# A change to a kernel

A Trainium2 kernel in Tile. Each change is traced through the code before it is run; then its result is given, and at the end why.

## The inputs

From the reference program:

~~~python
D_MODEL = 4096
BATCH = 1
SEQ = 256
DEPTH = 1
N_META = 16
ATTN_HEADS = 16
HEAD_DIM = 128
D_ATTN = ATTN_HEADS * HEAD_DIM
D_CONV = D_MODEL - D_ATTN
CONV_GROUPS = 16
CONV_WIDTH = 3
D_MIX = D_ATTN + D_CONV
D_IN = 4 * D_ATTN + 4 * D_CONV
Q_BLOCK = 128
EPS = 1e-6
kernel_name = "hymba_stickbreak_shortconv_hybrid"
_drawn_inputs = setup_inputs
def setup_inputs(seed: int = 0) -> dict:
    key = jax.random.key(seed)
    ks = jax.random.split(key, 10)
    f32 = jnp.float32
    x = jax.random.normal(ks[0], (BATCH, SEQ, D_MODEL), f32)
    meta_tokens = jax.random.normal(ks[1], (N_META, D_MODEL), f32)
    norm_g = 1.0 + 0.01 * jax.random.normal(ks[2], (DEPTH, D_MODEL), f32)
    w_in = jax.random.normal(ks[3], (DEPTH, D_MODEL, D_IN), f32) * (D_MODEL ** -0.5)
    conv_w = jax.random.normal(ks[4], (DEPTH, CONV_WIDTH, D_CONV), f32) * (CONV_WIDTH ** -0.5)
    attn_norm_g = 1.0 + 0.01 * jax.random.normal(ks[5], (DEPTH, D_ATTN), f32)
    conv_norm_g = 1.0 + 0.01 * jax.random.normal(ks[6], (DEPTH, D_CONV), f32)
    w_out = jax.random.normal(ks[7], (DEPTH, D_MIX, D_MODEL), f32) * (D_MIX ** -0.5)
    final_norm_g = 1.0 + 0.01 * jax.random.normal(ks[8], (D_MODEL,), f32)
    return {"x": x, "meta_tokens": meta_tokens, "norm_g": norm_g, "w_in": w_in,
            "conv_w": conv_w, "attn_norm_g": attn_norm_g, "conv_norm_g": conv_norm_g,
            "w_out": w_out, "final_norm_g": final_norm_g}
def setup_inputs(seed=0):
    import zlib
    import numpy as np
    out = dict(_drawn_inputs(seed))
    spreads = {}
    factors = {'norm_g': 4.176, 'attn_norm_g': 8.0, 'conv_norm_g': 8.0, 'final_norm_g': 5.659}
    for name, (base, spread) in spreads.items():
        noise = np.random.default_rng([zlib.crc32(name.encode()), seed]).standard_normal(out[name].shape)
        drawn = base * np.exp(spread * noise) if base else spread * noise
        out[name] = __import__('jax').numpy.asarray(drawn.astype(out[name].dtype))
    for name, factor in factors.items():
        out[name] = (out[name] * factor).astype(out[name].dtype)
    return out
~~~

## The kernel

This version passes the check below. Parts that the changes do not touch are left out, as marked.

~~~python
import math
from contextlib import ExitStack
import concourse.bass as bass
import concourse.tile as tile
from concourse import mybir
from concourse._compat import with_exitstack
F32 = mybir.dt.float32
F32R = mybir.dt.float32r
I32 = mybir.dt.int32
AF = mybir.ActivationFunctionType
ALU = mybir.AluOpType
AX = mybir.AxisListType
P = 128
D = 4096
KC = D // P
SEQ = 256
META = 16
L = SEQ + META
XROW = 320
HEADS = 16
UNITS = 32
UNITS_PER = 16
GROUPS = 8
EPS = 1e-6
ZW = 416
NEG = -1.0e30
SEED = float(0x5F1FFFF9)
NA = 2.38924456
NB = 0.703952253
RS = -0.375 * NB
WARM = 10
LOADS, SPLITS, RING = 8, 5, 6
HELD = (1, 4, 7, 10, 13)
LENT = (2, 5, 8, 11, 14, 15, 6, 3, 9)
SJ = (2, 1, 5, 4, 8, 11, 7, 14, 15, 10, 6, 13, 3, 9)
OUT_ORDER = (0, 1, 2, 3, 8, 4, 9, 5, 10, 6, 11, 7, 12, 13, 14, 15)
OUT_FIRST = (0, 1, 2, 3, 4, 5, 6, 7, 8, 9, 14, 10, 15, 11, 12, 13)
OUT_SJ = (8, 9, 10, 11, 12, 13)
MIXED = {(0, "A"): 1, (1, "B"): 2, (3, "A"): 3, (5, "B"): 4, (7, "B"): 5, (11, "A"): 6}
def hwid(g):
    return 384 if g == GROUPS + 3 else 512
def sevens(g):
    return OUT_SJ[1:4] if g == GROUPS else OUT_SJ if g > GROUPS else SJ if g else ()
def seven(g, j):
    return j in sevens(g)
def in_pieces():
    out, zone = [], []
    def pair(g, j):
        for q in "ABTU" if seven(g, j) else "AB":
            out.append((q, g, j))
    def block(u, b, kcs):
        for kc in kcs:
            out.append(("p", (u, b), kc))
    def blocks_of(g, pairs):
        return [(2 * g + u, b, kcs) for u, b in pairs for kcs in ((0, 1), (2, 3))]
    first = ((0, 0), (0, 1), (0, 2), (0, 3), (1, 0), (1, 1), (1, 2))
    last = ((1, 3),)
    for g in range(GROUPS):
        plain = [j for j in range(KC // 2) if not seven(g, j)]
        left = blocks_of(g - 1, last) if g else []
        for n, j in enumerate(plain):
            if left:
                block(*left.pop(0))
            pair(g, j)
            if g == 0 and 4 <= j < 13:
                out.append(("x", j - 4))
        zone += [("R", g)] * (len(out) - len(zone))
        todo = blocks_of(g, first)
        for j in sevens(g):
            pair(g, j)
            block(*todo.pop(0))
        for t in todo:
            block(*t)
        zone += [("S", g)] * (len(out) - len(zone))
    for i, t in enumerate(blocks_of(GROUPS - 1, last)):
        block(*t)
        if i:
            out.append(("m", 0))
    zone += [("Z", GROUPS - 1)] * (len(out) - len(zone))
    return out, zone
G0, CW0, AG0, CG0, NPAR = 0, 32, 80, 96, 112
@with_exitstack
def kernel_body(ctx, tc, xt, xin, xm, par, fg, w1, w2, out):
    nc = tc.nc
    const = ctx.enter_context(tc.tile_pool(name="const", bufs=1))
    wk = ctx.enter_context(tc.tile_pool(name="wk", bufs=1))
    wp = ctx.enter_context(tc.tile_pool(name="wp", bufs=4))
    wp.tile([P, 56], F32, name="pad_w", bufs=1)
    wk.tile([P, 32], F32, name="pad_wk")
    pp = ctx.enter_context(tc.tile_pool(name="pp", bufs=1, space=bass.MemoryType.PSUM))
    dp = ctx.enter_context(tc.tile_pool(name="dp", bufs=1, space=bass.MemoryType.DRAM))
    turn = [0]
    free = [[4, 5, 6, 7]]
    hd = {}
    def bank(nm, i=None):
        if i is None:
            i = free[0][turn[0] % len(free[0])]
            turn[0] += 1
        return pp.tile([P, 512], F32, tag=f"b{i}", name=nm)
    ones = wk.tile([P, P], F32, tag="zl0", name="ones")
    nc.vector.memset(ones, 1.0 / P)
    warm = bank("warm")
    for _ in range(WARM):
        nc.tensor.matmul(out=warm[:, :P], lhsT=ones, rhs=ones, start=True, stop=True)
    pt = const.tile([P, NPAR], F32, name="pt")
    nc.sync.dma_start(out=pt, in_=par)
    pieces, zone = in_pieces()
    ends, fin, top = {}, {}, {}
    for i, p in enumerate(pieces):
        if p[0] == "p":
            ends[p[1]] = i
        elif p[0] in "ABTU":
            top[p[1]] = i
        if p[0] == "p" and zone[i][0] == "S":
            fin[p[1][0] // 2] = i
    n1 = len(pieces)
    for g in range(GROUPS, GROUPS + 4):
        for at_, j in enumerate(OUT_ORDER if g > GROUPS else OUT_FIRST):
            for q in "ABTU" if seven(g, j) else "AB":
                pieces.append((q, g, j))
                if g == GROUPS and (at_, q) in MIXED:
                    pieces.append(("m", MIXED[at_, q]))
        fin[g] = len(pieces) - 1
    for kc in range(8):
        pieces.append(("o", 8, kc))
    n = len(pieces)
    real = [i for i, p in enumerate(pieces) if p[0] in "ABTUpo"]
    nth = {i: sum(k < i for k in real) for i in range(n)}
    where, c1, c2 = {}, 0, 0
    for i, p in enumerate(pieces):
        if p[0] in "pAB" and i < n1:
            where[i] = w1[c1]
            c1 += 1
        elif p[0] in "ABo":
            where[i] = w2[c2]
            c2 += 1
    sumd = {j: dp.tile([P, 2, 4, P], F32, name=f"sumd{j}") for j in LENT}
    mixd = [dp.tile([P, 4, SEQ], F32, name=f"mixd{g}") for g in range(GROUPS - 1)]
    ident = const.tile([P, P], F32, name="ident")
    nc.vector.memset(ident, 0.0)
    nc.gpsimd.affine_select(out=ident, in_=ident, pattern=[[-1, P]], compare_op=ALU.not_equal, fill=1.0,
                            base=0, channel_multiplier=1)
    eight = const.tile([P, META], F32, name="eight")
    nc.vector.memset(eight, 1.0)
    nc.gpsimd.affine_select(out=eight, in_=eight, pattern=[[-8, META]], compare_op=ALU.is_ge, fill=0.0,
                            base=0, channel_multiplier=1)
    nc.gpsimd.affine_select(out=eight, in_=eight, pattern=[[8, META]], compare_op=ALU.is_ge, fill=0.0,
                            base=7, channel_multiplier=-1)
    at = const.tile([P, 4 * P], F32, name="at")
    nc.vector.memset(at[:, :P], 0.0)
    a3 = const.tile([META, P], F32, name="a3")
    nc.vector.memset(a3, 0.0)
    zmask = const.tile([P, L], F32, name="zmask")
    nc.vector.memset(zmask, 0.0)
    nc.gpsimd.affine_select(out=zmask[:, L - P:], in_=zmask[:, L - P:], pattern=[[-1, P]],
                            compare_op=ALU.is_gt, fill=NEG, base=0, channel_multiplier=1)
    one = const.tile([P, 1], F32, name="one")
    nc.vector.memset(one, 1.0)
    half = const.tile([P, 1], F32, name="half")
    nc.vector.memset(half, 0.5)
    rstd = const.tile([P, L], F32, name="rstd")
    rt = const.tile([P, 2], F32, name="rt")
    rq = const.tile([P, 2], F32, name="rq")
    rt2 = const.tile([P, 2], F32, name="rt2")
    fac = const.tile([P, 8], F32, name="fac")
    sq9 = const.tile([P, 9], F32, name="sq9")
# ... lines 167 to 179 left out
    def small(nm):
        return [wk.tile([P, 8], F32, tag=f"sm{i}", name=f"{nm}{i}") for i in range(3)]
    xctx = ExitStack()
    xp = xctx.enter_context(tc.tile_pool(name="xp", bufs=1, side="right"))
    xs = [xp.tile([P, 4, 2, XROW], F32R, name=f"xs{j}") for j in range(8)]
    xp.tile([P, 40], F32, name="pad_x")
    sctx = ExitStack()
    sp = sctx.enter_context(tc.tile_pool(name="sp", bufs=1))
    S = {j: sp.tile([P, 2, 4, P], F32R, name=f"sum{j}") for j in HELD}
    xr = {}
    def load_x(j, parts=1):
        t = wk.tile([P, 2, L], F32, tag="cb0" if j % 2 else "cq", name=f"xr{j}")
        for i in range(parts):
            c = slice(2 * i // parts, 2 * (i + 1) // parts)
            nc.sync.dma_start(out=t[:, c, :], in_=xt[:, 2 * j + c.start:2 * j + c.stop, :])
        xr[j] = t
    def prep_x(j, parts=1):
        t = xr.pop(j)
        x = xs[j // 2][:, 2 * (j % 2):2 * (j % 2) + 2, :, :L]
        for i in range(2):
            g = pt[:, G0 + 2 * j + i:G0 + 2 * j + i + 1]
            if i or parts == 2:
                nc.vector.tensor_scalar(out=t[:, i, :], in0=t[:, i, :], scalar1=g, scalar2=None, op0=ALU.mult)
            else:
# ... lines 204 to 212 left out
    def lent(j):
        return sp.tile([P, 2, 4, P], F32R, tag="lent", name=f"lent{j}", bufs=2)
    def late_sums(j):
        x = xs[j // 2][:, 2 * (j % 2):2 * (j % 2) + 2, :, META:L].bitcast(F32)
        t = wk.tile([P, 2, SEQ], F32, tag="cb1", name=f"xt{j}")
        nc.vector.tensor_tensor(out=t, in0=x[:, :, 0], in1=x[:, :, 1], op=ALU.add)
        d = lent(j)
        f = raw_sums(t, j)
        yield 2
        nc.scalar.copy(out=d[:, 0], in_=f)
        yield 1
        nc.vector.tensor_tensor(out=d[:, 1], in0=f, in1=d[:, 0].bitcast(F32), op=ALU.subtract)
        yield 1
        nc.sync.dma_start(out=sumd[j], in_=d.bitcast(F32))
    def kept_sums(d, t, j):
        f = raw_sums(t, f"o{j}")
        yield 2
        nc.scalar.copy(out=d[:, 0], in_=f)
        yield 1
        nc.vector.tensor_tensor(out=d[:, 1], in0=f, in1=d[:, 0].bitcast(F32), op=ALU.subtract)
    def raw_sums(t, j):
        a11, a21 = t[:, 0, :P], t[:, 0, P:]
        a12, a22 = t[:, 1, :P], t[:, 1, P:]
        f = wk.tile([P, 4, P], F32, tag="u2", name=f"sf{j}", bufs=2)
        v = nc.gpsimd
        v.tensor_tensor(out=f[:, 0, :], in0=a21, in1=a22, op=ALU.subtract)
        v.tensor_tensor(out=f[:, 2, :], in0=a11, in1=a21, op=ALU.subtract)
        v.tensor_tensor(out=f[:, 1, :], in0=f[:, 0, :], in1=a11, op=ALU.subtract)
        v.tensor_tensor(out=f[:, 3, :], in0=a12, in1=f[:, 1, :], op=ALU.add)
        return f
    def token_sums(dst, t, j):
        f = raw_sums(t, j)
        nc.scalar.copy(out=dst[:, 0], in_=f)
        nc.vector.tensor_tensor(out=dst[:, 1], in0=f, in1=dst[:, 0].bitcast(F32), op=ALU.subtract)
    mixh, mixl = [], []
    def open_mix(g0):
        if g0 == 0:
            sctx.close()
        mixp = ctx.enter_context(tc.tile_pool(name=f"mixp{g0}", bufs=1))
        mixh.extend(mixp.tile([P, 4, SEQ], F32R, name=f"mixh{g}") for g in range(g0, g0 + 4))
        mixl.extend(mixp.tile([P, 4, SEQ], F32R, name=f"mixl{g}") for g in range(g0, g0 + 4))
    raws, splits, S2 = {}, {}, {}
    def load(i):
        p = pieces[i]
        if p[0] in "TU":
            return
        if p[:2] == ("A", 0) and p[2] > 0:
            load_x(p[2])
        if p[0] == "A" and 0 < p[1] < GROUPS and p[2] in LENT and seven(*p[1:]):
            S[p[2]] = lent(p[2])
            nc.sync.dma_start(out=S[p[2]].bitcast(F32), in_=sumd[p[2]])
        t = wp.tile([P, 1024], F32, tag="raw", name=f"raw{i}", bufs=5)
        raws[i] = t
        if p[0] == "x":
            if p[1] < 8:
                r, c = divmod(p[1], 4)
                nc.sync.dma_start(out=t, in_=xin[r * P:(r + 1) * P, c * 1024:(c + 1) * 1024])
            else:
                nc.sync.dma_start(out=t[:, :512], in_=xm)
        elif p[0] == "m":
            nc.sync.dma_start(out=t.rearrange("p (a b) -> p a b", a=4), in_=mixd[p[1]])
        elif i < 2:
            for h in range(2):
                nc.sync.dma_start(out=t[:, 512 * h:512 * h + 512], in_=where[i][:, 512 * h:512 * h + 512])
                if i == 0 and h == 0:
                    nc.sync.dma_start(out=xr[0][:, 1:, :], in_=xt[:, 1:2, :])
        else:
            w = 2 * hwid(p[1]) if p[0] in "AB" else 1024
            nc.sync.dma_start(out=t[:, :w], in_=where[i][:, :w])
    sums = {}
    def split(i):
        p = pieces[i]
        if p[:2] == ("A", 0):
            prep_x(p[2], 2 if p[2] == 0 else 1)
        parts = 2 if i < 2 else 1
        if p[0] == "x":
            t = raws.pop(i)
            w = 1024 if p[1] < 8 else 512
            nc.scalar.activation(out=t[:, :w], in_=t[:, :w], func=AF.Square, accum_out=sq9[:, p[1]:p[1] + 1])
            return
        if p[0] == "m":
            t = raws.pop(i).rearrange("p (a b) -> p a b", a=4)
            h, lo = mixh[p[1]], mixl[p[1]]
            nc.scalar.copy(out=h, in_=t)
            for q in range(2):
                j = 2 * p[1] + q
                if j in OUT_SJ:
                    if j < 12:
                        S2[j] = fgs["pool"].tile([P, 2, 4, P], F32R, tag=f"keep{j - 8}", name=f"osum{j}")
                    else:
                        S2[j] = wk.tile([P, 2, 4, P], F32R, tag="cq" if j == 12 else "cb0", name=f"osum{j}")
                    later(now[0], kept_sums, S2[j], t[:, 2 * q:2 * q + 2], j)
            return lambda: nc.vector.tensor_tensor(out=lo, in0=t, in1=h.bitcast(F32), op=ALU.subtract)
        t = sums.pop(p) if p[0] in "TU" else raws.pop(i)
        two = p[0] in "AB" and seven(p[1], p[2])
        hw = hwid(p[1]) if p[0] in "ABTU" else 512
        w = hw if two and p[0] == "B" else 2 * hw
        if n - 8 <= i < n - RING:
            h, lo = (fgs["pool"].tile([P, 1024], F32R, tag=f"keep{2 * (i - n + 8) + q}", name=f"keep{i}_{q}")
                     for q in range(2))
        else:
            h = wp.tile([P, 1024], F32R, tag="wh", name=f"wh{i}", bufs=RING)
            lo = wp.tile([P, 1024], F32R, tag="wl", name=f"wl{i}", bufs=RING)
        splits[i] = (h, lo)
        def low(c):
            nc.vector.tensor_tensor(out=lo[:, c], in0=t[:, c], in1=h[:, c].bitcast(F32), op=ALU.subtract)
        for q in range(parts):
            c = slice(q * w // parts, (q + 1) * w // parts)
            nc.scalar.copy(out=h[:, c], in_=t[:, c])
            if parts == 2:
                low(c)
        if parts == 2:
            return
        if two and p[0] == "A":
            sums[p] = t
        elif two:
            s = wp.tile([P, 1024], F32, tag="tt", name=f"t{i}", bufs=1)
            sums[("T",) + p[1:]], sums[("U",) + p[1:]] = s, t
        def rest():
            if not two or p[0] == "A":
                low(slice(0, w))
                return
            a = sums.pop(("A",) + p[1:])
            c1, c2 = slice(0, hw), slice(hw, 2 * hw)
            nc.vector.tensor_tensor(out=s[:, :2 * hw].rearrange("p (a b) -> p a b", a=2),
                                    in0=a[:, :2 * hw].rearrange("p (a b) -> p a b", a=2),
                                    in1=t[:, c2].unsqueeze(1).broadcast_to([P, 2, hw]), op=ALU.add)
            nc.vector.tensor_tensor(out=t[:, c2], in0=a[:, c2], in1=s[:, c1], op=ALU.add)
            low(c1)
            nc.vector.tensor_tensor(out=t[:, c1], in0=t[:, c1], in1=t[:, c2], op=ALU.add)
        return rest
    psum = {}
    def mm_k(ps, b, k, h, lo):
        x = xs[k // 4][:, k % 4, :, :L]
        s = 0 if b < 2 else META - 2
        o = ps[:, s:L]
        nc.tensor.matmul(out=o, lhsT=h, rhs=x[:, 0, s:], start=k == 0, stop=False)
        nc.tensor.matmul(out=o, lhsT=h, rhs=x[:, 1, s:], start=False, stop=False)
        nc.tensor.matmul(out=o, lhsT=lo, rhs=x[:, 0, s:], start=False, stop=k == KC - 1)
    def mm_p(key, j, a, h, lo):
        o = psum[key][:, :hwid(key[0])]
        last = left[key] == 1
        nc.tensor.matmul(out=o, lhsT=a[1], rhs=h, start=key not in begun, stop=False)
        begun.add(key)
        nc.tensor.matmul(out=o, lhsT=a[0], rhs=h, start=False, stop=False)
        nc.tensor.matmul(out=o, lhsT=a[0], rhs=lo, start=False, stop=last)
        left[key] -= 1
    begun, left = set(), {}
    D11, D12, D21, D22, P1, P5, P7, P6 = range(8)
    USES = {"A": (P1, D12), "B": (D11,), "T": (P5, P7), "U": (D21, P6)}
    def works(i):
        _, g, j = pieces[i]
        lo_, hi_ = slice(0, hwid(g)), slice(hwid(g), 2 * hwid(g))
        def a(t, kk):
            k = 2 * j + kk
            if g >= GROUPS:
                return [m[k // 4][:, k % 4, t * P:(t + 1) * P] for m in (mixh, mixl)]
            return [xs[k // 4][:, k % 4, q, META + t * P:META + (t + 1) * P] for q in range(2)]
        if not seven(g, j):
            return {"A": ((D11, a(0, 0), lo_), (D21, a(1, 0), lo_), (D12, a(0, 1), hi_), (D22, a(1, 1), hi_)),
                    "B": ((D11, a(0, 1), lo_), (D21, a(1, 1), lo_), (D12, a(0, 0), hi_), (D22, a(1, 0), hi_))}
        def s(q):
            t = (S2 if g >= GROUPS else S)[j]
            return [t[:, 0, q - 1], t[:, 1, q - 1]]
        return {"A": ((P1, a(0, 0), lo_), (D12, s(4), hi_)), "B": ((D11, a(0, 1), lo_),),
                "T": ((P5, s(1), lo_), (P7, s(3), hi_)), "U": ((D21, a(1, 1), lo_), (P6, s(2), hi_))}
    for q, g, j in (p for p in pieces if p[0] in "ABTU"):
        for o in USES[q] if seven(g, j) else (D11, D21, D12, D22):
            left[g, o] = left.get((g, o), 0) + 1
    def mm_in(i):
        p = pieces[i]
        if p[0] in "xm":
            return
        wh, wl = splits.pop(i)
        if p[0] == "p":
            _, (u, b), kc = p
            if kc == 0:
                psum[u, b, "p"] = bank(f"mm{u}_{b}", block_bank(i))
            for kk in range(8):
                c = slice(kk * P, (kk + 1) * P)
                mm_k(psum[u, b, "p"], b, kc * 8 + kk, wh[:, c], wl[:, c])
            return
        for q, st, c in works(i)[p[0]]:
            key = p[1], q
            if key not in begun:
                psum[key] = bank(f"P{q}_{p[1]}", (q + 4 * p[1]) % 8)
            mm_p(key, p[2], st, wh[:, c], wl[:, c])
    def block_bank(i):
        kind, g = zone[i]
        (u, b), d = pieces[i][1], 4 * (g % 2)
        if kind == "R":
            return 4 - d
        if kind == "Z":
            return d + 2 * ((2 * u + b) % 2)
        return d + D22 if g else (4, 5, 6, 0, 1, 2, 4)[4 * u + b]
    def spare(i):
        kind, g = zone[i] if i < n1 else ("Z", GROUPS - 1)
        d = 4 * (g % 2)
        if kind == "R":
            return [(4 - d + q) % 8 for q in (3, 1, 2)] if g else [7]
        if kind == "Z":
            return [d + 3, d + 1]
        return [d + D22] if g else [7]
    tasks, now = [], [0]
    def later(at, fn, *args):
        tasks.append((at, fn, args))
    def run_tasks(i):
        while True:
            ready = [t for t in tasks if t[0] <= i]
            if not ready:
                return
            t = min(ready, key=lambda t: t[0])
            tasks.remove(t)
            g = t[2] if t[1] is None else t[1](*t[2])
            if g is not None:
                k = next(g, None)
                if k is not None:
                    tasks.append((after(i, k), None, g))
    V, A, G, T = nc.vector, nc.scalar, nc.gpsimd, nc.tensor
    def finish_stats():
        sst = wk.tile([P, 8], F32, tag="sm3", name="sst")
# ... lines 434 to 436 left out
        rep = wk.tile([P, 3, P], F32, tag="u2", name="rep", bufs=2)
# ... lines 438 to 443 left out
        m = wk.tile([P, L], F32, tag="zm", name="xmean")
        V.tensor_scalar(out=m, in0=ss[:, :L], scalar1=1.0 / 32.0, scalar2=None, op0=ALU.mult)
        x, y, t = (wk.tile([P, L], F32, tag=q, name=f"st{q}", bufs=2 if q == "u2" else 1) for q in ("u2", "zl0", "kT1"))
# ... lines 447 to 456 left out
    def blocks(dst, src, n, i):
        d = dst.rearrange("p (c x) -> p c x", c=n)
        s = src.rearrange("p (c x) -> p c x", c=n)
        for j in range(4):
            A.copy(out=d[32 * j:32 * j + 32, :, 32 * i:32 * i + 32], in_=s[32 * i:32 * i + 32, :, 32 * j:32 * j + 32])
    cy = {}
    def k_block(u, src):
        kt = wk.tile([P, L], F32, tag=f"kT{u % 2}", name=f"kT{u}")
        V.tensor_tensor(out=kt, in0=src, in1=rstd, op=ALU.mult)
        hd[u, "k"] = kt
    def v_block(u, src, at_):
        vt = wk.tile([P, L + META], F32, tag="vt", name=f"vt{u}")
        G.memset(vt[:, L:L + META], 0.0)
        V.tensor_tensor(out=vt[:, :L], in0=src, in1=rstd, op=ALU.mult)
        def vtrans():
            y = wk.tile([P, 416], F32, tag="zs", name=f"yv{u}")
            V.transpose(out=y[:, :L + META], in_=vt[:, :L + META])
            yield 1
            vv = wk.tile([P, 2 * P], F32, tag=f"vv{u % 2}", name=f"vv{u}")
            for i in range(4):
                blocks(vv, y[:, :2 * P], 2, i)
                yield 1
            v3 = wk.tile([META, P], F32, tag=f"v3{u % 2}", name=f"v3{u}")
            for i in range(4):
                A.copy(out=v3[:, 32 * i:32 * i + 32], in_=y[32 * i:32 * i + META, 2 * P:2 * P + 32])
            hd[u, "v"] = (vv, v3)
        later(at_, vtrans)
    def c_block(u, src):
        c = wk.tile([P, SEQ + 2], F32, tag="cc", name=f"cc{u}")
        V.tensor_tensor(out=c, in0=src, in1=rstd[:, META - 2:], op=ALU.mult)
        hd[u, "c"] = c
    def h_block(u, src, at_):
        c = hd.pop((u, "c"))
        V.tensor_tensor(out=c, in0=src, in1=c, op=ALU.mult)
        def conv():
            V.tensor_tensor(out=c, in0=c, in1=rstd[:, META - 2:], op=ALU.mult)
            yield 1
            y = wk.tile([P, SEQ], F32, tag=f"cy{u % 2}", name=f"cy{u}")
            w = [pt[:, CW0 + 3 * u + i:CW0 + 3 * u + i + 1] for i in range(3)]
            A.mul(out=y, in_=c[:, 0:SEQ], mul=w[0])
            yield 1
            V.scalar_tensor_tensor(out=y, in0=c[:, 1:SEQ + 1], scalar=w[1], in1=y, op0=ALU.mult, op1=ALU.add)
            V.scalar_tensor_tensor(out=y, in0=c[:, 2:SEQ + 2], scalar=w[2], in1=y, op0=ALU.mult, op1=ALU.add)
            cy[u] = y
        later(at_, conv)
    def plain_block(u, b, e):
        ps = psum.pop((u, b, "p"))
        if b == 0:
            k_block(u, ps[:, :L])
        elif b == 1:
            v_block(u, ps[:, :L], after(e, 1))
        elif b == 2:
            c_block(u, ps[:, META - 2:L])
        else:
            h_block(u, ps[:, META - 2:L], after(e, 1))
    gr = {}
    def open_rows(g):
        cb = wk.tile([P, 2, 512], F32, tag=f"cb{g % 2}", name=f"cb{g}")
        gr[g] = dict(cb=cb)
        if g:
            A.copy(out=cb[:, 1], in_=psum.pop((g, D22)))
    def evict(g):
        s = gr[g]
        cq = s["cq"] = wk.tile([P, 2, 512], F32, tag="cq", name=f"cq{g}")
        cb = s["cb"]
        if g:
            p1, p5, p7, p6 = (psum.pop((g, q)) for q in (P1, P5, P7, P6))
            A.copy(out=cq[:, 0], in_=p1)
            V.tensor_tensor(out=cb[:, 0], in0=p6, in1=cq[:, 0], op=ALU.add)
            V.tensor_tensor(out=cq[:, 1], in0=p7, in1=cb[:, 0], op=ALU.add)
            V.tensor_tensor(out=cb[:, 1], in0=p5, in1=cb[:, 1], op=ALU.add)
            V.tensor_tensor(out=cb[:, 0], in0=p5, in1=cb[:, 0], op=ALU.subtract)
            V.tensor_tensor(out=cb[:, 1], in0=cb[:, 1], in1=cq[:, 1], op=ALU.subtract)
        for q, d in ((D11, cq[:, 0]), (D21, cq[:, 1]), (D12, cb[:, 0])):
            if g:
                V.tensor_tensor(out=d, in0=psum.pop((g, q)), in1=d, op=ALU.add)
            else:
                A.copy(out=d, in_=psum.pop((g, q)))
        if not g:
            A.copy(out=cb[:, 1], in_=psum.pop((g, D22)))
        for c, q in (("cq", "h"), ("cb", "c")):
            v = s[c].rearrange("p t (u w x) -> p t u w x", u=2, w=2)
            s[q] = v[:, :, :, 0, :], v[:, :, :, 1, :]
    def silu(g, q):
        z = gr[g][q][1]
        s = wk.tile([P, 2, 2, P], F32, tag="u2", name=f"sg{q}{g}", bufs=2)
        for t in range(2):
            A.activation(out=s[:, t], in_=z[:, t], func=AF.Sigmoid, scale=rt[:, t:t + 1])
            G.tensor_tensor(out=z[:, t], in0=z[:, t], in1=s[:, t], op=ALU.mult)
    def conv_out(g):
        bb, z = gr[g]["c"]
        for t in range(2):
            G.tensor_tensor(out=z[:, t], in0=z[:, t], in1=bb[:, t], op=ALU.mult)
            for u in range(2):
                y = cy[2 * g + u].rearrange("p (t x) -> p t x", t=2)
                G.tensor_tensor(out=z[:, t, u], in0=z[:, t, u], in1=y[:, t], op=ALU.mult)
    def squares(g, q):
        y = gr[g][q][1]
        if "ss" not in gr[g]:
            gr[g]["ss"] = wk.tile([P, 8], F32, tag="sm3", name=f"ss{g}")
        ss = gr[g]["ss"]
        j = wk.tile([P, P], F32, tag="junk", name=f"j{q}{g}")
        f = 0 if q == "h" else 4
        for t in range(2):
            for u in range(2):
                c = f + 2 * u + t
                A.activation(out=j, in_=y[:, t, u], func=AF.Square, scale=(rt if q == "h" else rt2)[:, t:t + 1],
                             accum_out=ss[:, c:c + 1])
    def norm(g):
        ss = gr[g]["ss"]
        V.tensor_scalar(out=ss, in0=ss, scalar1=1.0 / P, scalar2=None, op0=ALU.mult)
        r = rsqrt_raw(ss, 8, EPS, *small(f"n{g}_"))
        V.tensor_tensor(out=ss, in0=r, in1=fac, op=ALU.mult)
        for f, q in ((0, "h"), (4, "c")):
            yield 1
            y = gr[g][q][1]
            for t in range(2):
                for u in range(2):
                    c = f + 2 * u + t
                    A.mul(out=y[:, t, u], in_=y[:, t, u], mul=ss[:, c:c + 1])
    def mix_t(g, q, u, o):
        y = gr[g][q][1]
        for t in range(2):
            T.transpose(out=o[:, t * P:(t + 1) * P], in_=y[:, t, u], identity=ident)
    def mix_out(g, q, us, o):
        m0 = 0 if q == "h" else 2
        gc = AG0 if q == "h" else CG0
        for i, u in enumerate(us):
            p = o[:, i * SEQ:(i + 1) * SEQ]
            gn = pt[:, gc + 2 * g + u:gc + 2 * g + u + 1]
            if g < GROUPS - 1:
                m = wk.tile([P, SEQ], F32, tag="u2", name=f"mf{q}{g}_{u}", bufs=2)
                A.mul(out=m, in_=p, mul=gn)
                A.dma_start(out=mixd[g][:, m0 + u, :], in_=m)
            else:
                h, lo = mixh[g][:, m0 + u, :], mixl[g][:, m0 + u, :]
                A.mul(out=h, in_=p, mul=gn)
                V.scalar_tensor_tensor(out=lo, in0=p, scalar=gn, in1=h.bitcast(F32), op0=ALU.mult, op1=ALU.subtract)
    def q_t(g):
        q = gr[g]["h"][0]
        o = bank(f"qT{g}")
        for u in range(2):
            for t in range(2):
                c = (2 * u + t) * P
                T.transpose(out=o[:, c:c + P], in_=q[:, t, u], identity=ident)
        yield 1
        A.copy(out=q, in_=o.rearrange("p (u t x) -> p t u x", u=2, t=2))
    def scores(g):
# ... lines 605 to 612 left out
        for u in range(2):
            zm[u] = (wk.tile([P, 512], F32, tag="u2", name=f"zm{g}_{u}", bufs=2) if u else
                     wk.tile([P, 448], F32, tag="zm", name=f"zm{g}_{u}"))[:, :ZW]
            l[u] = wk.tile([P, 448], F32, tag=f"zl{u}", name=f"zl{g}_{u}")[:, :ZW]
# ... lines 617 to 627 left out
    def weights(g, u):
        zm, l = gr[g].pop(("z", u))
        s = wk.tile([P, 416], F32, tag="zs", name=f"zs{g}_{u}")
# ... lines 631 to 636 left out
        za = wk.tile([P, 512], F32, tag="u2", name=f"za{g}_{u}", bufs=2) if u else wk.tile([P, 448], F32, tag="zm", name=f"za{g}_{u}")
# ... lines 638 to 640 left out
        A.activation(out=a, in_=s[:, :288].rearrange("p (a b) -> p a b", a=2)[:, :, :P], func=AF.Exp)
        A.activation(out=za[:, :P], in_=s[:, 272:400], func=AF.Exp)
        A.activation(out=za[:, 3 * P:3 * P + META], in_=s[:, P:P + META], func=AF.Exp)
        A.activation(out=za[:, 3 * P + 32:3 * P + 32 + META], in_=s[:, 400:], func=AF.Exp)
        gr[g]["za", u] = za
    def trans(g, u):
        za = gr[g].pop(("za", u))
        y = wk.tile([P, 448], F32, tag=f"zl{u}", name=f"ya{g}_{u}")
        V.transpose(out=y, in_=za)
        yield 1
        for i in range(4):
            blocks(at[:, P:], y[:, :3 * P], 3, i)
            if i < 3 and (g < GROUPS - 1 or i == 1):
                yield 1
        V.tensor_copy(out=at[:META, P - META:P], in_=y[96:96 + META, 400:416])
        V.tensor_copy(out=a3[:, P - META:], in_=y[96:96 + META, 432:448])
    def po_mm(g, u, o):
        vv, v3 = hd[2 * g + u, "v"]
        T.matmul(out=o[:, :P], lhsT=at[:, 2 * P:3 * P], rhs=vv[:, :P], start=True, stop=False)
        T.matmul(out=o[:, :P], lhsT=at[:, :P], rhs=vv[:, P:], start=False, stop=True)
        T.matmul(out=o[:, P:SEQ], lhsT=at[:, 3 * P:], rhs=vv[:, :P], start=True, stop=False)
        T.matmul(out=o[:, P:SEQ], lhsT=at[:, P:2 * P], rhs=vv[:, P:], start=False, stop=False)
        T.matmul(out=o[:, P:SEQ], lhsT=a3, rhs=v3, start=False, stop=True)
    def po_out(g, u, o):
        gt = gr[g]["h"][1][:, :, u]
        V.tensor_tensor(out=gt, in0=o[:, :SEQ].rearrange("p (t x) -> p t x", t=2), in1=gt, op=ALU.mult)
    def conv_t(us):
        o = bank(f"ct{us[0]}")
        for n, u in enumerate(us):
            for t in range(2):
                T.transpose(out=o[:, n * SEQ + t * P:n * SEQ + (t + 1) * P], in_=cy[u][:, t * P:(t + 1) * P], identity=ident)
        yield 1
        for n, u in enumerate(us):
            A.copy(out=cy[u], in_=o[:, n * SEQ:(n + 1) * SEQ])
    def po(g, u):
        o = bank(f"po{g}_{u}")
        po_mm(g, u, o)
        yield 1
        po_out(g, u, o)
    def mix(g, q):
        o = bank(f"mx{q}{g}")
        for u in range(2):
            mix_t(g, q, u, o[:, u * SEQ:(u + 1) * SEQ])
        yield 1
        mix_out(g, q, (0, 1), o)
    def after(i, k):
        return real[min(nth[i] + k, len(real) - 1)]
    def slot(g, c):
        return pieces.index(("B", g, sevens(g)[c]))
    def plan_group(g):
        f = fin[g]
        e = ends[2 * g + 1, 3]
        end = g == GROUPS - 1
        later(after(f, 1), silu, g, "h")
        later(after(f, 1), q_t, g)
        later(after(f, 2), silu, g, "c")
        later(after(f, 3), scores, g)
        later(after(f, 6), weights, g, 0)
        later(after(f, 8), weights, g, 1)
        later(after(f, 8), trans, g, 0)
        if end:
            later(after(e, 5), conv_t, (2 * g, 2 * g + 1))
            later(after(e, 7), conv_out, g)
            later(after(f, 11), po, g, 0)
            later(after(f, 11), trans, g, 1)
            later(after(f, 14), po, g, 1)
            later(after(f, 16), squares, g, "h")
            later(after(f, 17), squares, g, "c")
            later(after(f, 18), norm, g)
            later(after(f, 20), mix, g, "h")
            later(after(f, 21), mix, g, "c")
            return
        t = [slot(g + 1, c) for c in range(len(SJ))]
        later(t[2], po, g, 0)
        later(after(t[2], 1), trans, g, 1)
        later(t[4], po, g, 1)
        later(t[5], squares, g, "h")
        later(t[6], conv_t, (2 * g, 2 * g + 1))
        later(after(t[6], 2), conv_out, g)
        later(t[8], squares, g, "c")
        later(t[9], norm, g)
        later(t[10], mix, g, "h")
        later(t[12], mix, g, "c")
    res, fgs, acc, sqs = [], {}, [], []
    def open_tail():
        hd["w_out"] = True
        xctx.close()
        open_mix(4)
        tp = ctx.enter_context(tc.tile_pool(name="tp", bufs=1, side="right"))
        res.extend(tp.tile([P, D], F32, name=f"res{t}") for t in range(2))
        acc.extend(tp.tile([P, 1], F32, name=f"acc{t}") for t in range(2))
        sqs.extend(tp.tile([P, 1], F32, name=f"sq{t}") for t in range(4))
        fgs["pool"] = tp
        for q in range(4):
            tp.tile([P, 1024], F32R, tag=f"keep{q}", name=f"none{q}")
        tp.tile([P, 22], F32, name="pad_k")
    def cols(nb):
        return (nb * 512, 512) if nb < 6 else (3072 + (nb - 6) * 384, 384 if nb < 8 else 256)
    def load_res(nb):
        c, w = cols(nb)
        for t in range(2):
            nc.sync.dma_start(out=res[t][:, c:c + w], in_=xin[t * P:(t + 1) * P, c:c + w])
        if nb % 2 == 0:
            fgs["tile"] = wk.tile([P, 1024], F32, tag="cb1", name=f"fg{nb}")
        o = 512 * (nb % 2)
        f = fgs["tile"][:, o:o + w]
        nc.sync.dma_start(out=f, in_=fg[:, c:c + w].broadcast_to([P, w]))
        fgs[nb] = f
    def out_sums(g):
        c, hw = 1024 * (g - GROUPS), hwid(g)
        p1, p5, p7, p6 = (psum.pop((g, q))[:, :hw] for q in (P1, P5, P7, P6))
        (r11, r12), (r21, r22) = ([res[t][:, c + hw * q:c + hw * q + hw] for q in range(2)] for t in range(2))
        s = wk.tile([P, 512], F32, tag="u2", name=f"os{g}", bufs=2)[:, :hw]
        A.copy(out=s, in_=p1)
        V.tensor_tensor(out=r11, in0=p1, in1=r11, op=ALU.add)
        V.tensor_tensor(out=s, in0=p6, in1=s, op=ALU.add)
        V.tensor_tensor(out=r12, in0=p5, in1=r12, op=ALU.add)
        V.tensor_tensor(out=r12, in0=r12, in1=s, op=ALU.subtract)
        V.tensor_tensor(out=s, in0=p7, in1=s, op=ALU.add)
        V.tensor_tensor(out=r22, in0=p5, in1=r22, op=ALU.add)
        V.tensor_tensor(out=r21, in0=r21, in1=s, op=ALU.add)
        V.tensor_tensor(out=r22, in0=r22, in1=s, op=ALU.subtract)
    def mm_out(i, ts):
        _, nb, kc = pieces[i]
        wh, wl = splits[i]
        _, w = cols(nb)
# ... lines 767 to 781 left out
    def out_block(nb, t):
        c, w = cols(nb)
        r = res[t][:, c:c + w]
        y = wk.tile([P, 512], F32, tag="u2", name=f"y{nb}_{t}", bufs=2)[:, :w]
        V.tensor_tensor(out=y, in0=psum.pop(("o", nb, t))[:, :w], in1=r, op=ALU.add)
        j = bank(f"junk{nb}_{t}")[:, :w] if nb == 8 else y
        if nb < 8:
            V.tensor_tensor(out=r, in0=y, in1=fgs[nb][:, :w], op=ALU.mult)
        q = (sqs[2 * (nb % 2) + t] if nb < 8 else sqs[t]) if nb else acc[t]
        A.activation(out=j, in_=y, func=AF.Square, accum_out=q)
        if nb == 8:
            V.tensor_tensor(out=r, in0=y, in1=fgs[nb][:, :w], op=ALU.mult)
        if 0 < nb < 8:
            later(after(now[0], 2 * (nb % 2) + t + 1), add_up, nb, t, q)
    def out_blocks(g):
        nb = 2 * (g - GROUPS)
        for q, b, t in ((D11, 0, 0), (D12, 1, 0), (D21, 0, 1), (D22, 1, 1)):
            psum["o", nb + b, t] = psum.pop((g, q))
        for b in range(2):
            for t in range(2):
                out_block(nb + b, t)
    def add_up(nb, t, q):
        V.tensor_tensor(out=acc[t], in0=acc[t], in1=q, op=ALU.add)
        if nb == 7:
            V.tensor_scalar(out=acc[t], in0=acc[t], scalar1=1.0 / D, scalar2=EPS, op0=ALU.mult, op1=ALU.add)
    def finish(t):
        x, xb, y, ys, u = (const.tile([P, 1], F32, name=f"fin{t}_{i}") for i in range(5))
# ... lines 809 to 817 left out
        v.tensor_scalar(out=u, in0=u, scalar1=-10.0 / 3.0, scalar2=u, op0=ALU.add, op1=ALU.mult)
        v.tensor_scalar(out=u, in0=u, scalar1=5.0, scalar2=ys, op0=ALU.add, op1=ALU.mult)
        c = 0
        for w, eng in ((256, v), (512, nc.scalar), (1024, v), (1024, nc.scalar), (1280, v)):
            r = res[t][:, c:c + w]
            if eng is v:
                v.tensor_scalar(out=r, in0=r, scalar1=u, scalar2=None, op0=ALU.mult)
            else:
                nc.scalar.mul(out=r, in_=r, mul=u)
            nc.sync.dma_start(out=out[t * P:(t + 1) * P, c:c + w], in_=r)
            c += w
    load_x0 = wk.tile([P, 2, L], F32, tag="cq", name="xr0")
    nc.sync.dma_start(out=load_x0[:, :1, :], in_=xt[:, :1, :])
    xr[0] = load_x0
    loaded, halved = 0, 0
    for g in range(GROUPS):
        plan_group(g)
    for q, j in enumerate(LENT):
        later(after(top[0], 5 * q // 2 + 1), late_sums, j)
    tasks.sort(key=lambda t: t[0])
    later(top[0], finish_stats)
    plain_end = {g: max(i for i in range(n1) if pieces[i][0] == "B" and pieces[i][1] == g and not seven(*pieces[i][1:]))
                 for g in range(GROUPS)}
    rest = []
    def lows():
        while rest:
            rest.pop(0)()
    for i in range(1 - SPLITS, n):
        ahead = min(4, max(0, i - (n - 16) + 5))
        while loaded < min(i + LOADS + ahead + 1, n):
            load(loaded)
            loaded += 1
        until = min(i + SPLITS + ahead + 1, n)
        if i == top[0] + 1:
            fixed = ExitStack()
            fixed.enter_context(tc.manual_schedule())
        if i == n - 8:
            fixed.close()
        now[0] = i
        p = pieces[max(i, 0)]
        if i >= 0:
            if "all" not in hd:
                free[0] = spare(i)
            if i < n1 or p[0] in "ABTUm":
                mm_in(i)
        while halved < until:
            lows()
            r = split(halved)
            halved += 1
            if r:
                rest.append(r)
        if i <= top[0]:
            lows()
        if i < 0:
            continue
        if i < n1:
            if p[0] == "p" and p[2] == 3:
                later(i + 1, plain_block, *p[1], i)
            if i in plain_end.values():
                later(i + 1, open_rows, p[1])
            if i in top.values():
                later(i + 1, evict, p[1])
                if p[1] == GROUPS - 1:
                    open_mix(0)
            if i == n1 - 1:
                open_tail()
        elif p[0] in "ABTUm":
            g = p[1]
            if p[0] == "U" and p[2] == sevens(g)[-1]:
                later(i + 1, out_sums, g)
            if p[0] == "B" and p[2] in (10, 6):
                load_res(2 * (g - GROUPS) + (p[2] == (6 if g > GROUPS else 10)))
            if i == fin[g]:
                later(i + 1, out_blocks, g)
        elif p[0] == "o":
            if "all" not in hd:
                hd["all"], turn[0], free[0] = True, 0, list(range(8))
            _, nb, kc = p
            final = nb == 8
            mm_out(i, (0,) if final else (0, 1))
            if kc == 3:
                load_res(nb)
            if kc == 7:
                for t in (0,) if final else (0, 1):
                    out_block(nb, t)
        run_tasks(i)
        lows()
    assert not tasks
    finish(0)
    for i in range(n - 8, n):
        mm_out(i, (1,))
    out_block(8, 1)
    finish(1)
def _w1(w_in, np):
    w = w_in.reshape(KC, P, 8, HEADS, P).transpose(2, 3, 1, 0, 4)
    q, k, v, g, b, c, h, z = w
    kinds = (k, v, c, h)
    out = []
    for p in in_pieces()[0]:
        if p[0] in "AB":
            us = 2 * p[1], 2 * p[1] + 1
            n1 = [t[u] for u in us for t in (q, g)]
            n2 = [t[u] for u in us for t in (b, z)]
            k1, k2 = (2 * p[2], 2 * p[2] + 1)[::1 if p[0] == "A" else -1]
            out.append(np.concatenate([t[:, k1] for t in n1] + [t[:, k2] for t in n2], axis=1))
        elif p[0] == "p":
            (u, kind), kc = p[1:]
            out.append(kinds[kind][u][:, 8 * kc:8 * kc + 8].reshape(P, 1024))
    return np.ascontiguousarray(np.stack(out))
def kernel(**inputs):
    import numpy as np
    import concourse.bacc as bacc
    from concourse.bass_utils import run_bass_kernel_spmd
    x = np.ascontiguousarray(np.asarray(inputs["x"])[0])
    meta = np.asarray(inputs["meta_tokens"])
# ... lines 933 to 935 left out
    w1 = _w1(w_in, np)
    w = w_out.reshape(2, GROUPS, 2, P, D).transpose(1, 0, 2, 3, 4).reshape(UNITS, P, D)
    out = []
    for c in range(0, 4096, 1024):
        hw = hwid(GROUPS + c // 1024)
        for j in OUT_ORDER if c else OUT_FIRST:
            m1, m2 = w[2 * j], w[2 * j + 1]
            for a, b in ((m1, m2), (m2, m1)):
                t = np.zeros((P, 1024), w.dtype)
                t[:, :2 * hw] = np.concatenate([a[:, c:c + hw], b[:, c + hw:c + 2 * hw]], axis=1)
                out.append(t)
    thin = w[:, :, 3840:].reshape(8, 4, P, 256).transpose(0, 2, 1, 3).reshape(8, P, 1024)
    w2 = np.concatenate([np.stack(out), thin], axis=0)
# ... lines 949 to 954 left out
    arrays = {
        "xt": np.ascontiguousarray(xt),
        "xin": x,
        "xm": np.ascontiguousarray(meta.reshape(P, 512)),
        "par": np.ascontiguousarray(par),
        "fg": np.ascontiguousarray(np.asarray(inputs["final_norm_g"]).reshape(1, D)),
# ... lines 961 to 964 left out
    args = [nc.dram_tensor(n, a.shape, mybir.dt.from_np(a.dtype), kind="ExternalInput").ap()
            for n, a in arrays.items()]
    o = nc.dram_tensor("out", (SEQ, D), F32, kind="ExternalOutput").ap()
# ... lines 968 to 972 left out
~~~

## The check

Each version is built for the chip and then run in the instruction-level simulator with its race detector on. The run must end, and the outputs must be finite and agree with the reference within bounds. A version can fail by a data race, a semaphore race, a deadlock, NaN or inf, wrong values, a read of memory that it has not written, or a refusal by the build. The simulator fills memory that was never written with NaN and refuses most reads of bytes that still belong to an earlier tile. Tile gives a tile its slot at its first write; tiles of one tag take their slots in the order in which the code first writes them, while other ready work may be reordered; a deadlock over slots is found when the kernel is built.

## Change 1, to the kernel above

~~~diff
--- before.py
+++ after.py
@@ -33,10 +33,10 @@
 HELD = (1, 4, 7, 10, 13)
 LENT = (2, 5, 8, 11, 14, 15, 6, 3, 9)
 SJ = (2, 1, 5, 4, 8, 11, 7, 14, 15, 10, 6, 13, 3, 9)
-OUT_ORDER = (0, 1, 2, 3, 8, 4, 9, 5, 10, 6, 11, 7, 12, 13, 14, 15)
-OUT_FIRST = (0, 1, 2, 3, 4, 5, 6, 7, 8, 9, 14, 10, 15, 11, 12, 13)
+OUT_ORDER = (0, 1, 8, 2, 9, 3, 10, 4, 11, 5, 12, 6, 13, 7, 14, 15)
+OUT_FIRST = (0, 1, 2, 3, 4, 5, 6, 7, 8, 12, 9, 14, 10, 15, 11, 13)
 OUT_SJ = (8, 9, 10, 11, 12, 13)
-MIXED = {(0, "A"): 1, (1, "B"): 2, (3, "A"): 3, (5, "B"): 4, (7, "B"): 5, (11, "A"): 6}
+MIXED = {(0, "A"): 1, (1, "B"): 2, (3, "A"): 3, (5, "A"): 4, (6, "B"): 6, (8, "A"): 5}
 def hwid(g):
     return 384 if g == GROUPS + 3 else 512
 def sevens(g):
@@ -120,6 +120,8 @@
                 pieces.append((q, g, j))
                 if g == GROUPS and (at_, q) in MIXED:
                     pieces.append(("m", MIXED[at_, q]))
+                if g == GROUPS and (at_, q) == (14, "A"):
+                    pieces.append(("k", 6))
         fin[g] = len(pieces) - 1
     for kc in range(8):
         pieces.append(("o", 8, kc))
@@ -269,7 +271,7 @@
                 nc.sync.dma_start(out=t, in_=xin[r * P:(r + 1) * P, c * 1024:(c + 1) * 1024])
             else:
                 nc.sync.dma_start(out=t[:, :512], in_=xm)
-        elif p[0] == "m":
+        elif p[0] in "mk":
             nc.sync.dma_start(out=t.rearrange("p (a b) -> p a b", a=4), in_=mixd[p[1]])
         elif i < 2:
             for h in range(2):
@@ -290,17 +292,19 @@
             w = 1024 if p[1] < 8 else 512
             nc.scalar.activation(out=t[:, :w], in_=t[:, :w], func=AF.Square, accum_out=sq9[:, p[1]:p[1] + 1])
             return
-        if p[0] == "m":
+        if p[0] in "mk":
             t = raws.pop(i).rearrange("p (a b) -> p a b", a=4)
+            if p[0] == "k":
+                for q in range(2):
+                    S2[12 + q] = wk.tile([P, 2, 4, P], F32R, tag="cb0" if q else "cq", name=f"osum{12 + q}")
+                    later(now[0], kept_sums, S2[12 + q], t[:, 2 * q:2 * q + 2], 12 + q)
+                return
             h, lo = mixh[p[1]], mixl[p[1]]
             nc.scalar.copy(out=h, in_=t)
             for q in range(2):
                 j = 2 * p[1] + q
-                if j in OUT_SJ:
-                    if j < 12:
-                        S2[j] = fgs["pool"].tile([P, 2, 4, P], F32R, tag=f"keep{j - 8}", name=f"osum{j}")
-                    else:
-                        S2[j] = wk.tile([P, 2, 4, P], F32R, tag="cq" if j == 12 else "cb0", name=f"osum{j}")
+                if j in OUT_SJ and j < 12:
+                    S2[j] = fgs["pool"].tile([P, 2, 4, P], F32R, tag=f"keep{j - 8}", name=f"osum{j}")
                     later(now[0], kept_sums, S2[j], t[:, 2 * q:2 * q + 2], j)
             return lambda: nc.vector.tensor_tensor(out=lo, in0=t, in1=h.bitcast(F32), op=ALU.subtract)
         t = sums.pop(p) if p[0] in "TU" else raws.pop(i)
@@ -381,7 +385,7 @@
             left[g, o] = left.get((g, o), 0) + 1
     def mm_in(i):
         p = pieces[i]
-        if p[0] in "xm":
+        if p[0] in "xmk":
             return
         wh, wl = splits.pop(i)
         if p[0] == "p":
@@ -692,23 +696,23 @@
         e = ends[2 * g + 1, 3]
         end = g == GROUPS - 1
         later(after(f, 1), silu, g, "h")
-        later(after(f, 1), q_t, g)
+        later(after(f, 2), q_t, g)
         later(after(f, 2), silu, g, "c")
-        later(after(f, 3), scores, g)
-        later(after(f, 6), weights, g, 0)
-        later(after(f, 8), weights, g, 1)
-        later(after(f, 8), trans, g, 0)
+        later(after(f, 4), scores, g)
+        later(after(f, 7), weights, g, 0)
+        later(after(f, 9), weights, g, 1)
+        later(after(f, 9), trans, g, 0)
         if end:
             later(after(e, 5), conv_t, (2 * g, 2 * g + 1))
             later(after(e, 7), conv_out, g)
-            later(after(f, 11), po, g, 0)
-            later(after(f, 11), trans, g, 1)
-            later(after(f, 14), po, g, 1)
-            later(after(f, 16), squares, g, "h")
+            later(after(f, 12), po, g, 0)
+            later(after(f, 12), trans, g, 1)
+            later(after(f, 16), po, g, 1)
             later(after(f, 17), squares, g, "c")
-            later(after(f, 18), norm, g)
-            later(after(f, 20), mix, g, "h")
-            later(after(f, 21), mix, g, "c")
+            later(after(f, 18), squares, g, "h")
+            later(after(f, 19), norm, g)
+            later(after(f, 21), mix, g, "h")
+            later(after(f, 22), mix, g, "c")
             return
         t = [slot(g + 1, c) for c in range(len(SJ))]
         later(t[2], po, g, 0)
@@ -717,8 +721,8 @@
         later(t[5], squares, g, "h")
         later(t[6], conv_t, (2 * g, 2 * g + 1))
         later(after(t[6], 2), conv_out, g)
-        later(t[8], squares, g, "c")
-        later(t[9], norm, g)
+        later(after(t[7], 2), squares, g, "c")
+        later(t[8], norm, g)
         later(t[10], mix, g, "h")
         later(t[12], mix, g, "c")
     res, fgs, acc, sqs = [], {}, [], []
@@ -858,7 +862,7 @@
         if i >= 0:
             if "all" not in hd:
                 free[0] = spare(i)
-            if i < n1 or p[0] in "ABTUm":
+            if i < n1 or p[0] in "ABTUmk":
                 mm_in(i)
         while halved < until:
             lows()
@@ -881,7 +885,7 @@
                     open_mix(0)
             if i == n1 - 1:
                 open_tail()
-        elif p[0] in "ABTUm":
+        elif p[0] in "ABTUmk":
             g = p[1]
             if p[0] == "U" and p[2] == sevens(g)[-1]:
                 later(i + 1, out_sums, g)
~~~

### Trace

1. The diff, in order.
- OUT_ORDER, OUT_FIRST: the order of the pairs in the output groups 8 to 11, and so the layout of w2.
- MIXED: where pieces m1 to m6 stand in group 8. The new ("k", 6) follows pair position 14, "A".
- load: "k" reads mixd[6] into a "raw" slot.
- split: S2[12] and S2[13] (wk tags "cq", "cb0") are now made by "k", not by m6.
- mm_in and the main loop: "k" is treated as "m" is.
- plan_group: q_t, scores, weights and trans move by one piece. For group 7, po, squares, norm and mix also move: norm 18 to 19, mix 20/21 to 21/22. For the other groups, squares "c" and norm are retimed.

2. Piece indices. Let F = fin[7]. F+1..F+4 are "p" pieces and F+5 is m0. Group 8 then runs: A0 6, m1 7, B0 8, A1 9, B1 10, m2 11, A2 12, B2 13, A3 14, m3 15, B3 16, A4 17, B4 18, A5 19, m4 20, B5 21, A6 22, B6 23, m6 24, A7 25, B7 26, A8 27, m5 28, B8 29, A12 30, B12 31, A9 32, ..., A14 36, A10 38, A11 44, k 45 (offsets from F). `real` excludes m and k, so after(f,12)=F+16, after(f,19)=F+25, after(f,21)=F+27, after(f,22)=F+29. Piece X is loaded at i=X-8 (`i + LOADS + ahead + 1`) and split at i=X-5.

3. Are mixh/mixl written before use? Pair j uses mixh[j//2]. m1 to m4 stand before j=2, 4, 6, 8; m6 (24) before j=12 (30); m5 (28) before j=10 (38). mix(7) writes mixh[7] by F+30, before j=14 at F+36. Every consumer follows its writer.

4. S2 and w2. Group 8 uses sevens 9, 10, 11, made by m4 and m5 with kept_sums finished at F+19 and F+27, before A9 (32) and A10 (38). S2[12] and S2[13] are made from F+40 to F+43 and first used in group 9. The host loop uses the same OUT_ORDER and OUT_FIRST, so the w2 tiles match the pieces. "k" takes no w2 entry, because `where` takes only "ABo".

5. Attention chain of group 7: q_t 2/3, scores 4, weights 7 and 9, trans 9 to 11, po(7,0) 12, trans(7,1) 12 to 14, po(7,1) 16/17, squares "h" 18, norm 19. Each reader follows its writer. Parts of scores and weights are left out, but their relative spacing is unchanged.

6. Question: does tag "u2" (two slots) stick? m4 is split at F+15, and raw_sums writes sf for 8 and 9 there, while za7_1 (also "u2") is read by `V.transpose(out=y, in_=za)` only at F+16. So sf9 on GpSimd waits for a Vector instruction that comes later in the code. Nothing on Vector before that transpose needs sf9 or later GpSimd work, so there is no cycle on this tag if each engine keeps its own order. The passing code already holds such an inversion (next step).

7. Tag "cb1" (one slot). cb7 has tag `f"cb{g % 2}"` = "cb1" and holds gr[7]["c"]; its last reader is mix_t in mix(7,"c"). load_res(0) takes `fgs["tile"] = wk.tile([P, 1024], F32, tag="cb1"` and fills it with `nc.sync.dma_start(out=f, in_=fg[...])`. For group 8 that fires at B6, i=F+23. So the sync queue must wait there until cb7 is released. In the version before the change, B6 is also at F+23 and mix "c" came later at after(f,21), so the same wait existed and was survivable.

8. Question: does the work that releases cb7 need a load queued behind that DMA? At i=F+23 the load loop runs first and has issued pieces up to F+31. load(F+32), which is A9, is issued at i=F+24 by `nc.sync.dma_start`, behind the blocked fg DMA. The Trainium skill says that a DMA's semaphore wait happens on the issuing sequencer before dispatch, so a later DMA of that queue does not pass it.

9. What release needs. norm(7) runs at r19=F+25; it yields 1 before "h" (F+26) and 1 before "c" (r21=F+27). The "c" part is `A.mul(out=y[:, t, u], in_=y[:, t, u], ...)` on ScalarE, and mix_t "c" at F+29 reads its result. Within i=F+27, splits run before run_tasks, with until=F+33, so `nc.scalar.copy(out=h[:, c], in_=t[:, c])` for piece F+32 stands on ScalarE ahead of these muls. The Trainium skill gives ScalarE a strict FIFO queue.

10. The cycle. Sync: fg0 DMA waits for cb7's release, with load of raw F+32 behind it. ScalarE: the copy of F+32 waits for that load, with the "c" muls behind it. TensorE: mix_t "c" waits for the muls. cb7's release waits for mix_t "c", and fg0 waits for the release. The ring is closed.

11. The same count before the change: norm was at 18, so the "c" muls were at r20. m4 stood after B5 and m5 after B7, with no m between B6 and B7, so r20=F+25. The splits ahead of them reached F+30, and loads up to F+31 preceded the fg DMA. That passed. Now the muls stand one real piece later, and m6 at F+24 adds one index: F+32 against F+31.

12. Could reordering open the ring? `tc.manual_schedule()` is entered at top[0]+1 and closed at n-8, so this stretch lies inside it and instructions stay in written order per engine. If the builder hoisted load(F+32) above the fg DMA, it would vanish.

13. The rest, briefly: "k" between A11 and B11 leaves at most four "raw" tiles alive out of five; "cq" is free by F+42, after mix "h" at F+27; keep0..3 are rewritten after U11 of group 11.

14. Weighing: values, initialised reads and space show no fault. The ring over "cb1" is certain on the written order and is met when slots are assigned or waits are run. The forecast is a deadlock.

Verdict before the run: it deadlocks (chance of passing: 8 in 100).

### Result

The version deadlocked.

~~~text
DeadlockException: Deadlock detected!
Tile fg0_16325 (needed by I-16326, InstDMACopy from kernel.py::751) is waiting for a slot of tag 'cb1' of pool 'wk' (bufs=1); all of that tag's slots are held by cb7_14041.
If the tiles on a line above must be live at the same time, raise bufs= for their tag or give some of them another tag.
  line 972, in kernel: with tile.TileContext(nc) as tc:
~~~

## Trying a fix

Step 10 found this ring: the message's fg0_16325, needed by I-16326 at line 751, waits for tag 'cb1' (bufs=1), held by cb7_14041. The repair must issue `load_res(0)` after mix "c" at F+29; triggering it at B12, F+31, keeps the new piece order and attention timings.

~~~diff
--- before.py
+++ after.py
@@ -890,5 +890,5 @@
             if p[0] == "U" and p[2] == sevens(g)[-1]:
                 later(i + 1, out_sums, g)
-            if p[0] == "B" and p[2] in (10, 6):
+            if p[0] == "B" and p[2] in ((10, 12) if g == GROUPS else (10, 6)):
                 load_res(2 * (g - GROUPS) + (p[2] == (6 if g > GROUPS else 10)))
             if i == fin[g]:
~~~

The transposes that last read cb7 are now written at F+29, before the fg0 DMA at F+31, so the blocked load of F+32 precedes it. Block 0 still loads before block 1 at B10, F+39, and both precede `out_sums` at F+49. Groups 9 to 11 keep their triggers. The remaining risk is a fault hidden behind this one, such as the "k" sums at F+40 or the earlier seven-product pairs of group 9; the recount finds room for both. Chance of passing: 83 in 100.

The patched version passed the check.

The pass confirms that no deadlock, race or wrong value is left for the check; the patched version was not run on a chip. The patch cures the fault and keeps the new piece order and attention timings. It issues `load_res(0)` at B12, F+31, eight indices after B6. The forecast's "must issue `load_res(0)` after mix "c"" is stricter than the ring: what opens the ring is that the load of F+32, written at F+24, stands ahead of the fg DMA. B12 is one place that gives this order, not the only one. The transposes that the forecast calls "now written at F+29" stood there before the patch too; only the DMA moved.

## Why change 1 failed

The rule that decides is that, inside `tc.manual_schedule()`, a DMA waiting for its slot holds back the loads written behind it on the same queue. It comes from the one-slot tag and the written order, which `tc.manual_schedule()` keeps on each engine.

Before change 1 the same inversion stood, but the "c" muls at F+25 followed copies only up to F+30, whose loads preceded the fg DMA.

On a chip. The build stops while the instructions are being ordered, so no program exists and nothing reaches a chip.

The trace in hindsight. The forecast was right. Steps 7 to 10 decided it and hold, and the indices of step 11 hold. Step 1 is loose: of group 7's squares only "h" moves (16 to 18), while "c" stays at 17.

The result fits the written order that step 12 assumed, though the message does not print the load of F+32. It settles step 14's "when slots are assigned or waits are run": slots.

Step 5 leaned on scores and weights, partly left out. Step 13's "at most four" raw tiles is asserted without a count. The patched version's pass fits steps 3, 4, 6 and 13, which named no fault.

To carry over. When the DMA that fills a tile is written on the load queue before the last reader of the tile whose slot it needs, list which loads stand behind that DMA, and check whether any in-order engine needs one of them before it reaches the releasing instruction.
